# Expert loop of the grouped MoE: the second half of the final layer norm is moved into the next pass, and the Pool row transfers are reordered to match

A Trainium2 kernel in raw Bass, reviewed for correctness before it was run.

## The reference

~~~python
import jax, jax.numpy as jnp
from jax import lax
import numpy as np
D_MODEL = 1024
BATCH = 1
SEQ = 512
DEPTH = 1
RWKV_HEADS = 8
RWKV_HEAD_DIM = 64
RWKV_WIDTH = RWKV_HEADS * RWKV_HEAD_DIM
DECAY_LORA = 32
ICLR_LORA = 32
VRES_LORA = 32
GATE_LORA = 96
SGU_GROUPS = 4
SGU_WIDTH = 256
SGU_CHUNK = 128
CONV_WIDTH = 256
CONV_KERNEL = 31
N_BRANCHES = 3
OFF_R = 0
OFF_K = OFF_R + RWKV_WIDTH
OFF_V = OFF_K + RWKV_WIDTH
OFF_WL = OFF_V + RWKV_WIDTH
OFF_AL = OFF_WL + DECAY_LORA
OFF_GL = OFF_AL + ICLR_LORA
RWKV_COLS = OFF_GL + GATE_LORA
OFF_SGU = RWKV_COLS
OFF_CONV = OFF_SGU + 2 * SGU_WIDTH
OFF_GATE = OFF_CONV + 2 * CONV_WIDTH
IN_COLS = OFF_GATE + N_BRANCHES * D_MODEL
OFF_VRES = IN_COLS
N_EXPERTS = 32
N_GROUPS = 4
EXPERTS_PER_GROUP = N_EXPERTS // N_GROUPS
TOP_K = 2
D_EXPERT = 512
EXPERT_BLOCK = 256
ALPHA = (2 * DEPTH) ** 0.25
BETA = (8 * DEPTH) ** -0.25
LN_EPS = 1e-5
GN_EPS = 64e-5
kernel_name = 'hybrid_rwkv7_sgu_conformer_grouped_moe'
def layer_norm(x, g, b):
    xf = x.astype(jnp.float32)
    mu = jnp.mean(xf, axis=-1, keepdims=True)
    var = jnp.mean(jnp.square(xf - mu), axis=-1, keepdims=True)
    return ((xf - mu) * lax.rsqrt(var + LN_EPS)).astype(x.dtype) * g + b
def token_shift_mix(p, mu):
    prev = jnp.pad(p, ((0, 0), (1, 0), (0, 0)))[:, :-1]
    return p + (prev - p) * mu
def wkv7_scan(r, decay, k, v, a, b):
    bsz, _, h, n = r.shape
    def step(state, inp):
        r_t, w_t, k_t, v_t, a_t, b_t = inp
        sa = jnp.einsum('bhvk,bhk->bhv', state, a_t)
        state = (state * w_t[:, :, None, :] + sa[..., None] * b_t[:, :, None, :]
                 + v_t[..., None] * k_t[:, :, None, :])
        return state, jnp.einsum('bhvk,bhk->bhv', state, r_t)
    xs = tuple(jnp.moveaxis(t, 1, 0) for t in (r, decay, k, v, a, b))
    _, y = lax.scan(step, jnp.zeros((bsz, h, n, n), jnp.float32), xs)
    return jnp.moveaxis(y, 0, 1)
def rwkv7_branch(r, k, v, wl, al, gl, w0, w_up, a0, a_up, g_up, k_k, k_a, r_k, gn_g, gn_b, w_o):
    f32 = jnp.float32
    bsz, seq, _ = r.shape
    def heads(t):
        return t.astype(f32).reshape(bsz, seq, RWKV_HEADS, RWKV_HEAD_DIM)
    w_log = -jax.nn.softplus(-(w0 + jnp.tanh(wl) @ w_up)) - 0.5
    decay = jnp.exp(-jnp.exp(heads(w_log)))
    iclr = jax.nn.sigmoid(a0 + al @ a_up)
    gate = jax.nn.sigmoid(gl) @ g_up
    kk = heads(k * k_k)
    kk = kk / jnp.maximum(jnp.sqrt(jnp.sum(kk * kk, axis=-1, keepdims=True)), 1e-12)
    kh = heads(k * (1 + (iclr - 1) * k_a))
    rh, vh, ah = heads(r), heads(v), heads(iclr)
    y = wkv7_scan(rh, decay, kh, vh, -kk, kk * ah)
    mu = jnp.mean(y, axis=-1, keepdims=True)
    var = jnp.mean(jnp.square(y - mu), axis=-1, keepdims=True)
    hn = (RWKV_HEADS, RWKV_HEAD_DIM)
    yn = (y - mu) * lax.rsqrt(var + GN_EPS) * gn_g.astype(f32).reshape(hn) + gn_b.astype(f32).reshape(hn)
    bonus = jnp.sum(rh * kh * r_k.astype(f32), axis=-1, keepdims=True) * vh
    out = (yn + bonus).reshape(bsz, seq, RWKV_WIDTH).astype(r.dtype) * gate
    return out @ w_o
def sgu_branch(pb, ln_g, ln_b, w_s, b_s, w_o):
    z = jax.nn.gelu(pb, approximate=False)
    u, v = z[..., :SGU_WIDTH], z[..., SGU_WIDTH:]
    v = layer_norm(v, ln_g, ln_b)
    bsz, seq, _ = v.shape
    vg = v.reshape(bsz, seq // SGU_CHUNK, SGU_CHUNK, SGU_GROUPS, SGU_WIDTH // SGU_GROUPS)
    causal = jnp.tril(jnp.ones((SGU_CHUNK, SGU_CHUNK), dtype=bool))
    w_c = jnp.where(causal, w_s, 0)
    mixed = jnp.einsum('gpq,bcqgd->bcpgd', w_c, vg) + jnp.transpose(b_s)[:, :, None]
    return (u * mixed.reshape(bsz, seq, SGU_WIDTH)) @ w_o
def conv_branch(pc, dw_kernel, dw_bias, ln_g, ln_b, w_o):
    h = pc[..., :CONV_WIDTH] * jax.nn.sigmoid(pc[..., CONV_WIDTH:])
    h = lax.conv_general_dilated(
        h, dw_kernel[:, None, :], window_strides=(1,), padding=[(CONV_KERNEL - 1, 0)],
        dimension_numbers=('NWC', 'WIO', 'NWC'), feature_group_count=CONV_WIDTH) + dw_bias
    h = jax.nn.silu(layer_norm(h, ln_g, ln_b))
    return h @ w_o
def grouped_moe(x, router_w, router_b, w_gate, w_up, w_down):
    bsz, seq, d = x.shape
    t = bsz * seq
    xf = x.reshape(t, d)
    scores = jax.nn.sigmoid((xf @ router_w).astype(jnp.float32))
    sel = (scores + router_b.astype(jnp.float32)).reshape(t, N_GROUPS, EXPERTS_PER_GROUP)
    group_score = jnp.sum(lax.top_k(sel, TOP_K)[0], axis=-1)
    grp = jnp.argmax(group_score, axis=-1)
    sel_in = jnp.take_along_axis(sel, grp[:, None, None], axis=1)[:, 0]
    _, local = lax.top_k(sel_in, TOP_K)
    expert = grp[:, None] * EXPERTS_PER_GROUP + local
    gate = jnp.take_along_axis(scores, expert, axis=1)
    gate = gate / jnp.sum(gate, axis=-1, keepdims=True)
    tk = t * TOP_K
    flat_e = expert.reshape(tk)
    flat_tok = jnp.repeat(jnp.arange(t, dtype=jnp.int32), TOP_K)
    flat_g = gate.reshape(tk)
    order = jnp.argsort(flat_e)
    e_sorted = flat_e[order]
    counts = jnp.bincount(flat_e, length=N_EXPERTS)
    padded = (counts + EXPERT_BLOCK - 1) // EXPERT_BLOCK * EXPERT_BLOCK
    pad_end = jnp.cumsum(padded)
    pad_start = pad_end - padded
    start = jnp.cumsum(counts) - counts
    dest = pad_start[e_sorted] + jnp.arange(tk, dtype=jnp.int32) - start[e_sorted]
    n_blocks = (tk + EXPERT_BLOCK - 1) // EXPERT_BLOCK + N_EXPERTS
    rows = n_blocks * EXPERT_BLOCK
    buf_tok = jnp.full((rows,), t, jnp.int32).at[dest].set(flat_tok[order])
    buf_gate = jnp.zeros((rows,), jnp.float32).at[dest].set(flat_g[order])
    block_expert = jnp.clip(
        jnp.searchsorted(pad_end, jnp.arange(n_blocks, dtype=jnp.int32) * EXPERT_BLOCK, side='right'),
        0, N_EXPERTS - 1)
    xb = jnp.take(xf, buf_tok, axis=0, mode='fill', fill_value=0).reshape(n_blocks, EXPERT_BLOCK, d)
    def expert_block(args):
        xblk, e = args
        h = jax.nn.silu(xblk @ w_gate[e]) * (xblk @ w_up[e])
        return h @ w_down[e]
    yb = lax.map(expert_block, (xb, block_expert)).reshape(rows, d)
    y = jnp.zeros((t, d), yb.dtype).at[buf_tok].add(yb * buf_gate[:, None].astype(yb.dtype), mode='drop')
    return y.reshape(bsz, seq, d)
def setup_inputs(seed: int = 0) -> dict:
    key = jax.random.key(seed)
    ks = iter(jax.random.split(key, 48))
    def nrm(shape, scale):
        return jax.random.normal(next(ks), shape, jnp.float32) * scale
    def uni(shape, lo, hi):
        return jax.random.uniform(next(ks), shape, jnp.float32, lo, hi)
    d, L = D_MODEL, DEPTH
    return {
        'x': nrm((BATCH, SEQ, d), 1.0),
        'w_in_first': nrm((d, IN_COLS), d ** -0.5),
        'w_in_rest': nrm((L - 1, d, IN_COLS + VRES_LORA), d ** -0.5),
        'rwkv_mu': uni((L, RWKV_COLS), 0.0, 1.0),
        'rwkv_mu_vres': uni((L - 1, VRES_LORA), 0.0, 1.0),
        'rwkv_w0': uni((L, RWKV_WIDTH), -5.0, 0.0),
        'rwkv_w_up': nrm((L, DECAY_LORA, RWKV_WIDTH), 0.5 * DECAY_LORA ** -0.5),
        'rwkv_a0': nrm((L, RWKV_WIDTH), 0.5),
        'rwkv_a_up': nrm((L, ICLR_LORA, RWKV_WIDTH), 0.5 * ICLR_LORA ** -0.5),
        'rwkv_g_up': nrm((L, GATE_LORA, RWKV_WIDTH), GATE_LORA ** -0.5),
        'rwkv_v0': nrm((L - 1, RWKV_WIDTH), 0.5),
        'rwkv_v_up': nrm((L - 1, VRES_LORA, RWKV_WIDTH), 0.5 * VRES_LORA ** -0.5),
        'rwkv_k_k': 0.85 + nrm((L, RWKV_WIDTH), 0.1),
        'rwkv_k_a': 1.0 + nrm((L, RWKV_WIDTH), 0.1),
        'rwkv_r_k': nrm((L, RWKV_HEADS, RWKV_HEAD_DIM), 0.1),
        'rwkv_gn_g': 1.0 + nrm((L, RWKV_WIDTH), 0.1),
        'rwkv_gn_b': nrm((L, RWKV_WIDTH), 0.01),
        'rwkv_w_o': nrm((L, RWKV_WIDTH, d), BETA * RWKV_WIDTH ** -0.5),
        'sgu_ln_g': 1.0 + nrm((L, SGU_WIDTH), 0.1),
        'sgu_ln_b': nrm((L, SGU_WIDTH), 0.01),
        'sgu_w': nrm((L, SGU_GROUPS, SGU_CHUNK, SGU_CHUNK), SGU_CHUNK ** -0.5),
        'sgu_b': 1.0 + nrm((L, SGU_GROUPS, SGU_CHUNK), 0.1),
        'sgu_w_o': nrm((L, SGU_WIDTH, d), BETA * SGU_WIDTH ** -0.5),
        'conv_dw': nrm((L, CONV_KERNEL, CONV_WIDTH), CONV_KERNEL ** -0.5),
        'conv_db': nrm((L, CONV_WIDTH), 0.01),
        'conv_ln_g': 1.0 + nrm((L, CONV_WIDTH), 0.1),
        'conv_ln_b': nrm((L, CONV_WIDTH), 0.01),
        'conv_w_o': nrm((L, CONV_WIDTH, d), BETA * CONV_WIDTH ** -0.5),
        'w_out': nrm((L, d, d), BETA * d ** -0.5),
        'ln1_g': 1.0 + nrm((L, d), 0.1),
        'ln1_b': nrm((L, d), 0.01),
        'router_w': nrm((d, N_EXPERTS), d ** -0.5),
        'router_b': nrm((N_EXPERTS,), 0.01),
        'moe_w_gate': nrm((L, N_EXPERTS, d, D_EXPERT), d ** -0.5),
        'moe_w_up': nrm((L, N_EXPERTS, d, D_EXPERT), d ** -0.5),
        'moe_w_down': nrm((L, N_EXPERTS, D_EXPERT, d), BETA * D_EXPERT ** -0.5),
        'ln2_g': 1.0 + nrm((L, d), 0.1),
        'ln2_b': nrm((L, d), 0.01),
    }
def reference(x, w_in_first, w_in_rest, rwkv_mu, rwkv_mu_vres, rwkv_w0, rwkv_w_up, rwkv_a0, rwkv_a_up,
              rwkv_g_up, rwkv_v0, rwkv_v_up, rwkv_k_k, rwkv_k_a, rwkv_r_k, rwkv_gn_g, rwkv_gn_b, rwkv_w_o,
              sgu_ln_g, sgu_ln_b, sgu_w, sgu_b, sgu_w_o, conv_dw, conv_db, conv_ln_g, conv_ln_b, conv_w_o,
              w_out, ln1_g, ln1_b, router_w, router_b, moe_w_gate, moe_w_up, moe_w_down, ln2_g, ln2_b):
    v_first = None
    for l in range(DEPTH):
        w_in = w_in_first if l == 0 else w_in_rest[l - 1]
        proj = x @ w_in
        pa = token_shift_mix(proj[..., :RWKV_COLS], rwkv_mu[l])
        r = pa[..., OFF_R:OFF_K]
        k = pa[..., OFF_K:OFF_V]
        v = pa[..., OFF_V:OFF_WL]
        wl = pa[..., OFF_WL:OFF_AL]
        al = pa[..., OFF_AL:OFF_GL]
        gl = pa[..., OFF_GL:RWKV_COLS]
        if l == 0:
            v_first = v
        else:
            vl = token_shift_mix(proj[..., OFF_VRES:], rwkv_mu_vres[l - 1])
            v = v + (v_first - v) * jax.nn.sigmoid(rwkv_v0[l - 1] + vl @ rwkv_v_up[l - 1])
        o_a = rwkv7_branch(r, k, v, wl, al, gl, rwkv_w0[l], rwkv_w_up[l], rwkv_a0[l], rwkv_a_up[l],
                           rwkv_g_up[l], rwkv_k_k[l], rwkv_k_a[l], rwkv_r_k[l], rwkv_gn_g[l], rwkv_gn_b[l],
                           rwkv_w_o[l])
        o_b = sgu_branch(proj[..., OFF_SGU:OFF_CONV], sgu_ln_g[l], sgu_ln_b[l], sgu_w[l], sgu_b[l], sgu_w_o[l])
        o_c = conv_branch(proj[..., OFF_CONV:OFF_GATE], conv_dw[l], conv_db[l], conv_ln_g[l], conv_ln_b[l],
                          conv_w_o[l])
        gates = jax.nn.sigmoid(proj[..., OFF_GATE:IN_COLS])
        merged = (gates[..., :D_MODEL] * o_a + gates[..., D_MODEL:2 * D_MODEL] * o_b
                  + gates[..., 2 * D_MODEL:] * o_c)
        x = layer_norm(ALPHA * x + merged @ w_out[l], ln1_g[l], ln1_b[l])
        moe_out = grouped_moe(x, router_w, router_b, moe_w_gate[l], moe_w_up[l], moe_w_down[l])
        x = layer_norm(ALPHA * x + moe_out, ln2_g[l], ln2_b[l])
    return x
_drawn_inputs = setup_inputs
def setup_inputs(seed=0):
    import zlib
    import numpy as np
    out = dict(_drawn_inputs(seed))
    spreads = {}
    factors = {'rwkv_w_up': 6.498,
     'rwkv_k_k': 3.744,
     'rwkv_gn_g': 2.758,
     'rwkv_gn_b': 24.944,
     'sgu_ln_g': 2.783,
     'sgu_ln_b': 22.682,
     'sgu_b': 2.94,
     'conv_db': 11.387,
     'conv_ln_b': 24.618,
     'ln2_b': 5.462,
     'conv_ln_g': 2.712}
    for name, (base, spread) in spreads.items():
        noise = np.random.default_rng([zlib.crc32(name.encode()), seed]).standard_normal(out[name].shape)
        drawn = base * np.exp(spread * noise) if base else spread * noise
        out[name] = __import__('jax').numpy.asarray(drawn.astype(out[name].dtype))
    for name, factor in factors.items():
        out[name] = (out[name] * factor).astype(out[name].dtype)
    return out
~~~

## The kernel before

This version passed the check below.

Parts that the change does not touch are left out, as marked.

~~~python
from contextlib import ExitStack
import numpy as np
import concourse.bass as bass
from concourse import mybir
F32 = mybir.dt.float32
I32 = mybir.dt.int32
U32 = mybir.dt.uint32
ALU = mybir.AluOpType
ACT = mybir.ActivationFunctionType
AX_X = mybir.AxisListType.X
ADD, SUB, MUL, MAX = ALU.add, ALU.subtract, ALU.mult, ALU.max
P = 128
T, D = 512, 1024
KT = D // P
TT = T // P
HD = 64
RW = 512
HP = RW // P
LORA_W, LORA_A, LORA_G = 32, 32, 96
SGU = 256
CONV, TAPS = 256, 31
OFF_WL = 3 * RW
OFF_GL = OFF_WL + LORA_W + LORA_A
OFF_SGU = OFF_GL + LORA_G
OFF_CONV = OFF_SGU + 2 * SGU
OFF_GATE = OFF_CONV + 2 * CONV
ALPHA = 2 ** 0.25
LN_EPS, GN_EPS = 1e-5, 64e-5
DECAY_SCALE = float(np.exp(-0.5))
N_EXP, GROUPS, TOPK, FE = 32, 4, 2, 512
PER_GROUP = N_EXP // GROUPS
SLOTS = 64
MORE = T * TOPK // SLOTS - 1
PASSES = N_EXP + MORE + 1
GU = KT * 2 * FE
WD = FE // P * D
CHUNK = 2 * 2 * FE
NCH = (GU + WD) // CHUNK
BIG = 1e30
MU, W0, A0, KK_, KA_, RK_, GNG, GNB, CDB, CLG, CLB, CDW = 0, 14, 18, 22, 26, 30, 34, 38, 42, 44, 46, 48
N_PAR = CDW + 2 * TAPS
CONSTS = {}
# ... lines 43 to 72 left out
TABLE = constant_table()
FILL = {"prep": 13, "turned": 2, "scores": 5, "solve": 1, "chain": 1, "y": 3, "var": 0}
EARLY_FILL = {"v_norm": 8, "conv_sum": 8, "conv_sq": 4, "conv_norm": 12}
CHUNKS = T // HD
GATE_TILES, EARLY = 3 * D // P, 4
PAIR_GATES = (GATE_TILES - EARLY) // HP
# ... lines 79 to 92 left out
TILES = column_tiles()
RING = 4
V_TILES = (4, 5)
# ... lines 96 to 101 left out
class Gates:
    def __init__(self):
        self.done = 0
    def step(self, n):
        first = self.done
        self.done += n
        return range(first, self.done)
def phase_of_gate(g):
    if g < EARLY:
        return 12 + g
    pair, n = divmod(g - EARLY, PAIR_GATES)
    return 12 + EARLY + (3 + PAIR_GATES) * pair + 3 + n
def program(nc, x_tok, xT, w_in, par, table, lora, rows, sgu_b, sgu_wT, w_o, w_out, router_w, zeros, w_gu, w_down, out):
    with ExitStack() as ctx:
        def sb(name, shape, dt=F32):
            return ctx.enter_context(nc.sbuf_tensor(name, shape, dt))
        def sem(name):
            return ctx.enter_context(nc.semaphore(name))
# ... lines 120 to 130 left out
        ARENA = 23100
        arena = sb("arena", [P, ARENA])
        pass_sb = sb("pass_sb", [P, T + FE // 2])
        half_rs = sb("half_rs", [P, 4])
        proj = ctx.enter_context(nc.psum_tensor("proj", [P, 2, T], F32))
        bank = ctx.enter_context(nc.psum_tensor("bank", [P, 6, T], F32))
# ... lines 137 to 141 left out
        CLG_S, GNG_S, EPS_CONV, EPS_GN, MU_LATE = N_PAR, N_PAR + 2, N_PAR + 6, N_PAR + 7, N_PAR + 8
        WL, HALF = (slice(0, LORA_W + LORA_A), slice(P // 2, P // 2 + LORA_W + LORA_A)), T // 2
# ... lines 144 to 154 left out
        PADDED = T + TAPS - 1
# ... lines 156 to 177 left out
        KS, VS = (slice(0, HD), slice(HD, P)), (slice(HD, P), slice(0, HD))
# ... lines 179 to 181 left out
        V, AK = (per_chunk(HD) for _ in range(2))
        BR, KR = (per_chunk(P) for _ in range(2))
        L16, L16T, LX, ZT = (per_chunk(HD) for _ in range(4))
        E, ET = (arena[:, at:at + T].rearrange("p (h j n) -> p h j n", h=2, j=TT) for at in (8 * T, 10 * T))
# ... lines 186 to 199 left out
        SETS = 4
# ... lines 201 to 218 left out
        x_now, ln2_g, ln2_b = (bank[:, 5, :], bank[:, 4, :]), proj[:, 0, :], proj[:, 1, :]
        pair = bank[:, 3, FE // 2:FE // 2 + 2]
        at = CONSTS["ident_twice"][0] + CONSTS["ident_twice"][1]
        y_e, y_low = const[:, at:at + T], const[:, at + T:at + 2 * T]
# ... lines 223 to 239 left out
        idx_tab, up_tab, low_tab, idx_now, up_now, low_now, out_now, more_i, extra_i, first_i = (
            late("raw", raw_flat, n).bitcast(I32) for n in (PASSES, PASSES, PASSES, 1, 1, 1, 1, 1, N_EXP, N_EXP))
        warm = late("raw", raw_flat, 3)
        at = place["raw"]
        x2 = raw_flat[:, at:at + T]
# ... lines 245 to 249 left out
        x1_dram = nc.dram_tensor("x1_rows", (T * 2, D // 2), F32).ap()
        y_dram = nc.dram_tensor("y_rows", (T * 2, D // 2), F32).ap()
# ... lines 252 to 294 left out
        s_low, s_up, s_outidx = sem("lower_index_ready"), sem("upper_index_ready"), sem("out_index_ready")
        s_xeTp, s_xeT, s_hp, s_silu, s_h, s_hTp, s_hT, s_yp, s_ye, s_yst, s_ylow = map(
            sem, ["xeT_psum", "xeT_out", "h_psum", "silu_ready", "h_ready", "hT_psum", "hT_out", "ye_psum", "ye_ready",
                  "lower_rows_stored", "lower_rows_in"])
        s_stat, s_pair, s_dev, s_root, s_x2 = map(sem, ["half_stats", "pair_stats_psum", "deviation_in", "deviation", "x2_ready"])
        s_base, s_sum, s_gains = sem("lower_rows_summed"), sem("rows_summed"), sem("gains_in_psum")
        s_norm2, s_y0 = sem("last_norm_steps"), sem("lower_rows_zeroed")
        block = ctx.enter_context(nc.Block())
# ... lines 303 to 375 left out
        def _(pool):
# ... lines 377 to 416 left out
                pool.tensor_tensor(merged[:, m, :], mtmp[:, 0, :], mtmp[:, 2, :], ADD).then_inc(s_merged, 1)
            pool.memset(xe, 0.0).then_inc(s_xe0, 1)
            pool.wait_ge(s_xe0, 1)
            pool.wait_ge(s_x1st, 16 * TT)
            pool.wait_ge(s_tab, 1)
            last_half_row = pool.to_reg(2 * T - 1)
            def gather(p):
                pool.tensor_copy(idx_now[:, 0:1], idx_tab[:, bass.ds(p, 1)]).then_inc(s_idx, 1)
                pool.wait_ge(s_idx, p + 1)
                pool.sem_inc(s_begun, 1)
                pool.indirect_dma_start(xe, None, x1_dram, bass.IndirectOffsetOnAxis(ap=idx_now[:, 0:1], axis=0),
                                        bounds_check=last_half_row, oob_is_err=False).then_inc(s_xe, 16)
            def next_tokens(p):
                pool.wait_ge(s_xe, p * 16 + 16)
                pool.wait_ge(s_xeTp, p + 1)
                pool.wait_ge(s_xnow, p + 1)
                gather(p + 1)
            def lower_rows(p, first=False):
                pool.tensor_copy(up_now[:, 0:1], up_tab[:, bass.ds(p, 1)]).then_inc(s_up, 1)
                pool.wait_ge(s_up, p + 1)
                if not first:
                    pool.wait_ge(s_yst, p * 16)
                pool.sem_inc(s_begun, 1)
                pool.indirect_dma_start(y_low, None, y_dram, bass.IndirectOffsetOnAxis(ap=up_now[:, 0:1], axis=0),
                                        bounds_check=last_half_row, oob_is_err=False).then_inc(s_ylow, 16)
            def scatter_lower(p):
                pool.tensor_copy(low_now[:, 0:1], low_tab[:, bass.ds(p, 1)]).then_inc(s_low, 1)
                pool.wait_ge(s_low, p + 1)
                pool.wait_ge(s_ye, p + 2)
                pool.sem_inc(s_begun, 1)
                pool.indirect_dma_start(y_dram, bass.IndirectOffsetOnAxis(ap=low_now[:, 0:1], axis=0), y_e, None,
                                        bounds_check=last_half_row, oob_is_err=False).then_inc(s_yst, 16)
            def scatter_out(p, first=False):
                if not first:
                    pool.wait_ge(s_ost, p * 16)
                pool.tensor_copy(out_now[:, 0:1], up_tab[:, bass.ds(p, 1)]).then_inc(s_outidx, 1)
                pool.wait_ge(s_outidx, p + 1)
                pool.wait_ge(s_x2, p + 1)
                pool.sem_inc(s_begun, 1)
                pool.indirect_dma_start(out_dram, bass.IndirectOffsetOnAxis(ap=out_now[:, 0:1], axis=0), x2, None,
                                        bounds_check=last_half_row, oob_is_err=False).then_inc(s_ost, 16)
            def one_pass(p, first=False):
                next_tokens(p + 1)
                scatter_lower(p)
                scatter_out(p, first)
                pool.wait_ge(s_ylow, p * 16 + 16)
                lower_rows(p + 1)
            gather(0)
            pool.wait_ge(s_more, 1)
            pool.memset(y_low, 0.0).then_inc(s_xe0, 1)
            next_tokens(0)
            pool.wait_ge(s_xe0, 2)
            pool.wait_ge(s_y0, 16 * (T // SLOTS))
            lower_rows(0, first=True)
            one_pass(0, first=True)
            with pool.Fori(1, N_EXP - 1) as i:
                one_pass(i)
            more = pool.value_load(more_i[0:1, 0:1], min_val=0, max_val=MORE)
            with pool.If(more > 0):
                with pool.Fori(0, more) as i:
                    one_pass(i + (N_EXP - 1))
            scatter_out(more + (N_EXP - 1))
            pool.wait_ge(s_ost, more * 16 + 16 * N_EXP)
            pool.wait_ge(s_yst, more * 16 + 16 * (N_EXP - 1))
            pool.wait_ge(s_ylow, more * 16 + 16 * N_EXP)
            pool.wait_ge(s_xe, more * 16 + 16 * (N_EXP + 1))
        @block.scalar
        def _(act):
            act.dma_start(par_sb[:, 0:N_PAR], par).then_inc(s_par, 16)
            act.dma_start(par_sb[WL[1], MU_LATE:MU_LATE + 2], par[WL[0], MU + 12:MU + 14]).then_inc(s_par, 16)
            state_ = {"phase": 0, "raw": 0, "seq": 0}
            def take(out, func, rows_=P, **kw):
                ph = state_["phase"]
                act.wait_ge(s_proj, ph + 1)
                n = SGU if 4 <= ph < 8 else T
                act.activation(out, proj[0:rows_, ph % 2, 0:n], func, **kw).then_inc(s_projfree, 1)
                state_["phase"] += 1
            def take_raw(rows_=P):
                n = state_["raw"]
                if n == 0:
                    act.wait_ge(s_pads, 2)
                if n >= 2:
                    act.wait_ge(s_rawfree, n - 1)
                ph = state_["phase"]
                act.wait_ge(s_proj, ph + 1)
                act.activation(raw[0:rows_, n % 2, 1:T + 1], proj[0:rows_, ph % 2, :], ACT.Copy).then_inc(s_projfree, 1)
                state_["phase"] += 1
                state_["raw"] += 1
            for i in range(2):
                take(conv_val[:, i, :], ACT.Copy)
            for i in range(2):
# ... lines 508 to 527 left out
            act.wait_ge(s_vstat, 1)
            act.activation(sgu_rs, sgu_rs, ACT.Sqrt).then_inc(s_vroot, 1)
            evac_gates(EARLY_FILL["v_norm"])
            act.wait_ge(s_lora, 2)
# ... lines 532 to 539 left out
            act.wait_ge(s_convvar, 1)
            act.activation(conv_rs, bank[:, 1, :], ACT.Sqrt, bias=par_col(EPS_CONV)).then_inc(s_convroot, 1)
            for i in range(2):
                act.wait_ge(s_convn, i + 1)
                act.wait_ge(s_scaled, 1)
                act.activation(conv_out[:, i, :], conv_sq[:, i, :], ACT.Silu, bias=par_col(CLB + i),
                               scale=par_col(CLG_S + i)).then_inc(s_convout, 1)
            evac_gates(EARLY_FILL["conv_norm"])
            act.wait_ge(s_early, 1)
            for hp in range(HP):
                take_raw()
                take_raw()
                act.wait_ge(s_z, hp + 1)
                act.activation(decay.rearrange("p (i t) -> p i t", i=2), bank[:, 0:2, 0:HALF], ACT.Sigmoid, bias=par_col(W0 + hp)).then_inc(s_decay, 1)
                act.activation(iclr.rearrange("p (i t) -> p i t", i=2), bank[:, 4:6, 0:HALF], ACT.Sigmoid, bias=par_col(A0 + hp)).then_inc(s_iclr, 1)
                act.wait_ge(s_cumlog, hp + 1)
                act.activation(cum, inv, ACT.Exp, scale=-DECAY_SCALE)
                act.activation(inv, inv, ACT.Exp, scale=DECAY_SCALE).then_inc(s_cum, 1)
                take_raw()
                act.wait_ge(s_ss, hp + 1)
                act.activation(norm, bank[:, 2, :], ACT.Sqrt).then_inc(s_norm, 1)
                evac_gates(FILL["prep"])
                act.wait_ge(s_tr, 4 * hp + 1)
# ... lines 563 to 568 left out
                evac_gates(FILL["turned"])
                evac_gates(FILL["scores"])
                def out(stage, *copies):
                    for g in range(2):
                        act.wait_ge(s_dm, 22 * hp + 2 * (stage - 1) + g + 1)
                        for dst, b in copies:
                            d = dst(g)
                            n = d.shape[-1]
                            ins = act.activation(d, bank[:, 3 * g + b, 0:TT * n].rearrange("p (j n) -> p j n", j=TT), ACT.Copy)
                        ins.then_inc(s_da, 1)
                out(1, (lambda g: E[:, g], 0))
                out(2, (lambda g: L16[:, g], 0))
                out(3, (lambda g: X0[:, g, :, VS[g]], 1))
                evac_gates(FILL["solve"])
                out(4, (lambda g: E[:, g], 0))
                for n in (4, 5):
                    evac_gates(FILL["solve"])
                out(6, (lambda g: E[:, g], 1))
                out(7, (lambda g: Y0[:, g], 0))
                out(8, (lambda g: L16T[:, g], 1))
                for n in (8, 9):
                    evac_gates(FILL["solve"])
                out(10, (lambda g: Y1[:, g], 0))
                evac_gates(FILL["chain"] * (CHUNKS - 1))
                act.wait_ge(s_ymm, hp + 1)
                act.activation(ysq, bank[:, 3, :], ACT.Square).then_inc(s_yc, 1)
                evac_gates(FILL["y"])
                act.wait_ge(s_var, hp + 1)
                act.activation(yrs, bank[:, 1, :], ACT.Sqrt, bias=par_col(EPS_GN)).then_inc(s_yroot, 1)
                evac_gates(FILL["var"])
            for c in range(TT + 1):
                if c < TT:
                    act.wait_ge(s_lnvar, c + 1)
                    act.activation(ln_rs[:, c:c + 1], ln_rs[:, c:c + 1], ACT.Sqrt).then_inc(s_lnroot, 1)
                if c:
                    act.wait_ge(s_x1Tp, c)
                    b = 2 * ((c - 1) % 2)
                    act.activation(x1T[:, (c - 1) % 2, :, :], bank[:, b:b + 2, :].rearrange("p b (k t) -> p (b k) t", k=4), ACT.Copy).then_inc(s_x1T, 1)
                    act.dma_start(x1_dram.rearrange("(t h) d -> t (h d)", h=2)[(c - 1) * P:c * P, :], x1[:, c - 1, :]).then_inc(s_x1st, 16)
            act.wait_ge(s_scp, 1)
            act.activation(scores[:, :, :], bank[:, 4, 0:TT * N_EXP].rearrange("p (c e) -> p c e", c=TT), ACT.Sigmoid).then_inc(s_score, 1)
            def keep_rows(p, n):
                act.wait_ge(s_xe, p * 16 + 16)
                act.activation(x_now[n], xe, ACT.Copy, scale=ALPHA).then_inc(s_xnow, 1)
            def one_pass(p, n, first=False):
                act.activation(warm[:, 1:2], warm[:, 0:1], ACT.Silu)
                act.wait_ge(s_hp, p + 1)
                act.activation(h_e, bank[:, 0, 0:FE // 2], ACT.Silu).then_inc(s_silu, 1)
                act.wait_ge(s_base, p + (2 if n is None else 1))
                keep_rows(p + 1, 0 if n is None else 1 - n)
                if first:
                    act.wait_ge(s_gains, 1)
                else:
                    act.wait_ge(s_yst, p * 16)
                    act.wait_ge(s_sum, p)
                act.wait_ge(s_yp, p + 2)
                act.activation(y_e, bank[:, 1, :], ACT.Copy, scale=gate_tab[:, bass.ds(p, 1)]).then_inc(s_ye, 1)
                act.activation(warm[:, 2:3], warm[:, 0:1], ACT.Sqrt)
                act.wait_ge(s_dev, p + 1)
                act.activation(half_rs[:, 2:3], pair[:, 1:2], ACT.Sqrt, bias=half_rs[:, 1:2], scale=0.5).then_inc(s_root, 1)
            act.wait_ge(s_more, 1)
            act.sem_inc(s_ye, 1)
            keep_rows(0, 0)
            one_pass(0, 0, first=True)
            one_pass(1, 1)
            with act.Fori(1, N_EXP // 2) as i:
                for n in range(2):
                    one_pass(act.snap(i * 2 + n, min_val=2, max_val=N_EXP - 1), n)
            more = act.value_load(more_i[0:1, 0:1], min_val=0, max_val=MORE)
            with act.If(more > 0):
                with act.Fori(0, more) as i:
                    one_pass(i + N_EXP, None)
        @block.vector
        def _(dve):
            seq = {"n": 0, "raw": 0}
            def then(ins):
                seq["n"] += 1
                ins.then_inc(s_dve, 1)
                dve.wait_ge(s_dve, seq["n"])
            dve.wait_ge(s_par, 32)
            dve.tensor_scalar(par_sb[:, CLG_S:CLG_S + 2], par_sb[:, CLG:CLG + 2], CONV ** 0.5, None, MUL)
            dve.memset(par_sb[:, EPS_CONV:EPS_CONV + 1], CONV * LN_EPS)
            dve.memset(par_sb[:, EPS_GN:EPS_GN + 1], HD * GN_EPS)
            dve.tensor_scalar(par_sb[:, GNG_S:GNG_S + 4], par_sb[:, GNG:GNG + 4], HD ** 0.5, None, MUL).then_inc(s_scaled, 1)
            dve.wait_ge(s_scaled, 1)
            dve.wait_ge(s_projfree, 4)
            dve.wait_ge(s_pads, 2)
            for i in range(2):
                dve.tensor_tensor(conv_in[:, i, TAPS - 1:PADDED], conv_val[:, i, :], conv_gate[:, i, :], MUL).then_inc(s_convin, 1)
            dve.wait_ge(s_convin, 2)
            for tap in range(TAPS):
                for i in range(2):
                    src, w = conv_in[:, i, tap:tap + T], par_col(CDW + TAPS * i + tap)
                    if tap >= 1:
                        dve.wait_ge(s_convacc, 2 * tap + i - 1)
                    if tap == 0:
                        ins = dve.tensor_scalar(conv_acc[:, i, :], src, w, par_col(CDB + i), MUL, ADD)
                    else:
                        ins = dve.scalar_tensor_tensor(conv_acc[:, i, :], src, w, conv_acc[:, i, :], MUL, ADD)
                    ins.then_inc(s_convacc, 1)
            def shift(dst, mu, rows_=P, done=None):
                n = seq["raw"]
                seq["raw"] += 1
                ph = 10 + n if n < 2 else 12 + EARLY + (3 + PAIR_GATES) * ((n - 2) // 3) + (n - 2) % 3
                dve.wait_ge(s_projfree, ph + 1)
                now, before = raw[0:rows_, n % 2, 1:T + 1], raw[0:rows_, n % 2, 0:T]
                then(dve.tensor_tensor(dst, before, now, SUB))
                dve.scalar_tensor_tensor(dst, dst, par_sb[0:rows_, MU + mu:MU + mu + 1], now, MUL, ADD).then_inc(s_rawfree, 1)
            dve.wait_ge(s_projfree, 8)
            for c in range(TT):
                ins = dve.bn_stats(sgu_stat[:, c, :], sgu_v[:, c, :])
            then(ins)
            for c in range(TT):
                ins = dve.bn_aggr(sgu_mv[:, c, :], sgu_stat[:, c, :])
            then(ins)
            dve.tensor_scalar(sgu_rs, sgu_mv[:, :, 1], LN_EPS, None, ADD).then_inc(s_vstat, 1)
            dve.wait_ge(s_vroot, 1)
# ... lines 686 to 853 left out
            NG = TT * GROUPS
            dve.memset(warm, 0.0)
            dve.memset(chosen[:, 0, :], 0.0)
            dve.wait_ge(s_score, 1)
# ... lines 858 to 873 left out
            GATE_, RANK, QUOT, BASE, PASS_, LEFT, TMP, ROW = range(2, 10)
# ... lines 875 to 885 left out
            KC = TOPK * TT
# ... lines 887 to 912 left out
            EXTRA, INCL, FIRST, ZERO = range(4)
            NM = T // SLOTS - 1
# ... lines 915 to 929 left out
            def over_passes(v):
                return v.unsqueeze(2).broadcast_to([P, KC, PASSES])
            then(dve.tensor_tensor(pass_hot[:, :, 0, :], bc("iota", KC, PASSES), over_passes(small[:, PASS_, :]), ALU.is_equal))
            dve.tensor_tensor(pass_hot[:, :, 1, :], pass_hot[:, :, 0, :], over_passes(small[:, ROW, :]), MUL)
            then(dve.tensor_tensor(pass_hot[:, :, 2, :], pass_hot[:, :, 0, :], over_passes(small[:, GATE_, :]), MUL))
            dve.tensor_tensor(pass_hot[:, :, 0, :], pass_hot[:, :, 0, :], over_passes(C("half_row")), MUL)
            for n in range(0, KC, 2):
                dve.tensor_tensor(slot_hot[:, n:n + 2, :], C("slot_iota").unsqueeze(1).broadcast_to([P, 2, P]),
                                  small[:, RANK, n:n + 2].unsqueeze(2).broadcast_to([P, 2, P]), ALU.is_equal).then_inc(s_hot, 1)
            dve.wait_ge(s_tabp, 1)
            tab = bank[:, 4, 0:3 * PASSES].rearrange("p (i q) -> p i q", i=3)
            dve.tensor_copy(gate_tab[:, :], tab[:, 2, :])
            dve.tensor_scalar(half_rs[:, 0:1], C("half"), 4.0 * T, None, ADD)
            dve.tensor_scalar(idx_tab[:, :], tab[:, 0, :], C("half"), 4.0 * T, ADD, ADD).then_inc(s_tab, 1)
            dve.tensor_scalar(up_tab[:, :], tab[:, 1, :], C("half"), 4.0 * T, ADD, ADD)
            lower = chosen[:, :, :].rearrange("p c e -> p (c e)")[:, 0:PASSES]
            then(dve.tensor_copy(lower, tab[:, 1, :]))
            then(dve.tensor_tensor(lower, tab[:, 0, :], lower, SUB))
            then(dve.tensor_scalar(low_tab[:, :], lower, half_rs[:, 0:1], None, ADD))
            dve.tensor_copy(more_i[:, :], count[:, INCL, N_EXP - 1:N_EXP]).then_inc(s_more, 1)
            dve.wait_ge(s_more, 1)
            def products(p):
                dve.wait_ge(s_hp, p + 1)
                dve.wait_ge(s_silu, p + 1)
                dve.tensor_tensor(h_e, h_e, bank[:, 0, FE // 2:FE], MUL).then_inc(s_h, 1)
                turned(p + 1)
                dve.wait_ge(s_hTp, p + 1)
                dve.tensor_copy(hT, bank[:, 3, 0:FE // 2].rearrange("p (c s) -> p c s", c=2)).then_inc(s_hT, 1)
            half_mv = ln_mv[:, 0, :]
            mean, dev_in, root = half_rs[:, 0:1], half_rs[:, 1:2], half_rs[:, 2:3]
            def finish(p, n, first=False):
                dve.wait_ge(s_xnow, p + 1)
                dve.wait_ge(s_ylow, p * 16 + 16)
                if not first:
                    dve.wait_ge(s_ost, p * 16)
                dve.tensor_tensor(x2, x_now[n], y_low, ADD).then_inc(s_base, 1)
                dve.wait_ge(s_base, p + 2)
                dve.wait_ge(s_ye, p + 2)
                dve.tensor_tensor(x2, x2, y_e, ADD).then_inc(s_sum, 1)
                dve.wait_ge(s_sum, p + 1)
                dve.bn_stats(ln_stat[:, 0, 0:6], x2).then_inc(s_norm2, 1)
                dve.wait_ge(s_norm2, p * 4 + 1)
                dve.memset(half_rs[:, 3:4], 0.0)
                dve.bn_aggr(half_mv, ln_stat[:, 0, 0:6]).then_inc(s_stat, 1)
                dve.wait_ge(s_pair, p + 2)
                dve.tensor_scalar(mean, pair[:, 0:1], 0.5, None, MUL)
                dve.scalar_tensor_tensor(dev_in, pair[:, 0:1], -0.5, half_mv[:, 0:1], MUL, ADD).then_inc(s_norm2, 1)
                dve.wait_ge(s_norm2, p * 4 + 2)
                dve.tensor_scalar(dev_in, dev_in, dev_in, LN_EPS, MUL, ADD).then_inc(s_dev, 1)
                dve.scalar_tensor_tensor(x2, x2, mean, ln2_g, SUB, MUL).then_inc(s_norm2, 1)
                dve.wait_ge(s_root, p + 1)
                dve.reciprocal(root, root).then_inc(s_norm2, 1)
                dve.wait_ge(s_norm2, p * 4 + 4)
                dve.scalar_tensor_tensor(x2, x2, root, ln2_b, MUL, ADD).then_inc(s_x2, 1)
            def turned(p):
                dve.wait_ge(s_xeTp, p + 1)
                dve.tensor_copy(xeT, bank[:, 2, :].rearrange("p (c s) -> p c s", c=4)).then_inc(s_xeT, 1)
            turned(0)
            dve.sem_inc(s_base, 1)
            dve.sem_inc(s_stat, 1)
            products(0)
            dve.wait_ge(s_lnback, 64)
            dve.tensor_copy(ln2_g, y_e)
            dve.tensor_copy(ln2_b, x2).then_inc(s_gains, 1)
            dve.wait_ge(s_gains, 1)
            finish(0, 0, first=True)
            products(1)
            finish(1, 1)
            with dve.Fori(1, N_EXP // 2) as i:
                for n in range(2):
                    p = dve.snap(i * 2 + n, min_val=2, max_val=N_EXP - 1)
                    products(p)
                    finish(p, n)
            more = dve.value_load(more_i[0:1, 0:1], min_val=0, max_val=MORE)
            with dve.If(more > 0):
                with dve.Fori(0, more) as i:
                    products(i + N_EXP)
                    finish(i + N_EXP, 0)
        @block.tensor
        def _(pe):
            st = {"phase": 0, "tile": 0}
            def open_phase():
                ph = st["phase"]
                st["phase"] += 1
                if ph >= 2:
                    pe.wait_ge(s_projfree, ph - 1)
                return ph % 2
            def tile_in():
                n = st["tile"]
                st["tile"] += 1
                pe.wait_ge(s_win[n % RING], 16 * (n // RING + (n % RING >= 2)))
                return n % RING
            def channels(w=P):
                slot, b = tile_in(), open_phase()
                for k in range(KT):
                    ins = pe.matmul(proj[0:w, b, :], ring[:, slot, k, 0:w], xT_sb[:, k, :], start=(k == 0), stop=(k == KT - 1))
                ins.then_inc(s_proj, 1)
            for k in range(KT):
                if k % 2 == 0:
                    pe.wait_ge(s_x[k // 2], 48)
                for b in range(2):
                    ins = pe.matmul(proj[:, b, :], ring[:, b, k, :], xT_sb[:, k, :], start=(k == 0), stop=(k == KT - 1))
                    if k == KT - 1:
                        ins.then_inc(s_proj, 1)
            st["phase"], st["tile"] = 2, 2
            for _ in range(2):
                channels()
            slot = tile_in()
            tile_in()
            for c in range(TT):
                b = open_phase()
                for k in range(KT):
                    ins = pe.matmul(proj[:, b, 0:SGU], xT_sb[:, k, c * P:(c + 1) * P],
                                    ring[:, slot:slot + 2, k, :], start=(k == 0), stop=(k == KT - 1))
                ins.then_inc(s_proj, 1)
            for _ in range(2):
                channels()
            slot, b = tile_in(), open_phase()
            for k in range(KT):
                for half, t0 in zip(WL, (0, HALF - 1)):
                    ins = pe.matmul(proj[half, b, 0:T // 2 + (t0 > 0)], ring[:, slot, k, 0:LORA_W + LORA_A],
                                    xT_sb[:, k, t0:HALF * (1 + (t0 > 0))], start=(k == 0), stop=(k == KT - 1))
            ins.then_inc(s_proj, 1)
# ... lines 1053 to 1086 left out
            for hp in range(HP):
# ... lines 1088 to 1130 left out
                fill(FILL["scores"])
                def stage(acts, dves, products, more=0):
                    for g in range(2):
                        if acts:
# ... lines 1135 to 1142 left out
                        ins.then_inc(s_dm, 1)
                    fill(more)
                more = FILL["solve"]
                pe.wait_ge(s_scev, 3 * hp + 1)
                stage(0, 0, lambda g: [(0, L16T[:, g], L16[:, g]), (1, L16[:, g], L16T[:, g])])
                pe.wait_ge(s_scev, 3 * hp + 3)
                stage(1, 1, lambda g: [(0, ET[:, g], E[:, g]), (2, E[:, g], ZT[:, g])])
                for g in range(2):
# ... lines 1151 to 1159 left out
                    ins.then_inc(s_dm, 1)
                fill(more)
                stage(3, 3, lambda g: [(0, L16[:, g], ZT[:, g])], more)
                stage(4, 0, lambda g: [(2, L16[:, g], E[:, g])], more)
                stage(0, 4, lambda g: [(2, LX[:, g], ZT[:, g]), (1, ZT[:, g], LX[:, g])])
                stage(0, 0, lambda g: [(0, ZT[:, g], X0[:, g])])
                stage(5, 5, lambda g: [(1, ET[:, g], E[:, g])], more)
                stage(7, 0, lambda g: [(2, L16T[:, g], L16[:, g])], more)
                stage(6, 6, lambda g: [(0, L16[:, g], Y0[:, g])])
                for g in range(2):
# ... lines 1170 to 1233 left out
                for k in range(KT):
                    ins = pe.matmul(bank[:, 4, c * N_EXP:(c + 1) * N_EXP], x1T[:, c % 2, k, :], rw_sb[:, k, :],
                                    start=(k == 0), stop=(k == KT - 1))
                if c == TT - 1:
                    ins.then_inc(s_scp, 1)
            pe.wait_ge(s_wout, 16)
            pe.wait_ge(s_projfree, st["phase"])
            mix(0)
            pe.wait_ge(s_m3, KT)
            pe.wait_ge(s_rw, 32)
            for c in range(TT):
                if c + 1 < TT:
                    mix(c + 1)
                if c:
                    router(c - 1)
                turn_x1(c)
            router(TT - 1)
            pe.wait_ge(s_chosen, 1)
            for n in range(TT + 1, 1, -1):
                pe.matmul(bank[:, 5, (TT + 1 - n) * N_EXP:(TT + 1) * N_EXP], C("ones"), chosen[:, 0:n, :], start=(n == TT + 1), stop=False)
            pe.matmul(bank[:, 5, 0:TT * N_EXP], C("earlier"), chosen[:, 1:, :], start=False, stop=True).then_inc(s_rank, 1)
            for n in range(TOPK * TT):
                if n % 2 == 0:
                    pe.wait_ge(s_hot, n // 2 + 1)
                if n == 0:
                    pe.wait_ge(s_score, 1)
                ins = pe.matmul(bank[:, 4, 0:3 * PASSES], slot_hot[:, n, :], pass_hot[:, n, :, :], start=(n == 0), stop=(n == TOPK * TT - 1))
            ins.then_inc(s_tabp, 1)
            pe.wait_ge(s_tab, 1)
            def turn(p):
                pe.wait_ge(s_xe, p * 16 + 16)
                pe.wait_ge(s_xeT, p)
                for c in range(4):
                    ins = pe.transpose(bank[:, 2, c * P:(c + 1) * P], xe[:, c * P:(c + 1) * P], C("ident"))
                ins.then_inc(s_xeTp, 1)
            def pair_stats(p):
                pe.wait_ge(s_stat, p + 1)
                for h in range(2):
                    ins = pe.matmul(pair[SLOTS * h:SLOTS * h + SLOTS, :], C("ident_twice"), ln_mv[:, 0, :], start=True, stop=True)
                ins.then_inc(s_pair, 1)
            def one_pass(p, b, loads, last):
                pe.wait_ge(s_xeT, p + 1)
                gu = [v.rearrange("p (k h n) -> p k h n", k=2, h=2) for v in w_chunk[b][0:4]]
                for k in range(KT):
                    if k == 4:
                        pair_stats(p)
                    if k % 2 == 0:
                        pe.wait_ge(s_w[b][k // 2], loads)
                    for h in range(2):
                        ins = pe.matmul(bank[SLOTS * h:SLOTS * h + SLOTS, 0, :], xeT[:, k % 4, SLOTS * (k // 4):SLOTS * (k // 4) + SLOTS],
                                        gu[k // 2][:, k % 2, h, :], start=(k == 0), stop=(k == KT - 1))
                    if k == KT - 1:
                        ins.then_inc(s_hp, 1)
                    elif k % 2 == 1 and last:
                        ins.then_inc(s_used, 1)
                turn(p + 1)
                pe.wait_ge(s_h, p + 1)
                for c in range(2):
                    ins = pe.transpose(bank[:, 3, c * P:(c + 1) * P], h_e[:, c * P:(c + 1) * P], C("ident"))
                ins.then_inc(s_hTp, 1)
                if last:
                    pe.sem_inc(s_used, 1)
                pe.wait_ge(s_hT, p + 1)
                pe.wait_ge(s_ye, p + 1)
                wd = [v.rearrange("p (f h n) -> p f h n", f=2, h=2) for v in w_chunk[b][4:6]]
                for f in range(4):
                    if f % 2 == 0:
                        pe.wait_ge(s_w[b][4 + f // 2], loads)
                    for h in range(2):
                        ins = pe.matmul(bank[SLOTS * h:SLOTS * h + SLOTS, 1, :], hT[:, f % 2, SLOTS * (f // 2):SLOTS * (f // 2) + SLOTS],
                                        wd[f // 2][:, f % 2, h, :], start=(f == 0), stop=(f == 3))
                    if f == 1 and last:
                        ins.then_inc(s_used, 1)
                ins.then_inc(s_yp, 1)
            turn(0)
            pe.wait_ge(s_first, 1)
            pe.sem_inc(s_yp, 1)
            def expert(e, b, loads):
                extra = pe.value_load(extra_i[0:1, bass.ds(e, 1)], min_val=0, max_val=MORE)
                first = pe.value_load(first_i[0:1, bass.ds(e, 1)], min_val=0, max_val=PASSES - 2)
                pe.wait_ge(s_yp, first + 1)
                pe.sem_inc(s_used, 1)
                with pe.If(extra > 0):
                    with pe.Fori(0, extra) as n:
                        one_pass(first + n, b, loads, False)
                one_pass(first + extra, b, loads, True)
            with pe.Fori(0, N_EXP // SETS) as i:
                for b in range(SETS):
                    expert(pe.snap(i * SETS + b, min_val=0, max_val=N_EXP - 1), b, i * 16 + 16)
            pe.wait_ge(s_more, 1)
            more = pe.value_load(more_i[0:1, 0:1], min_val=0, max_val=MORE)
            pair_stats(more + N_EXP)
def tiles_of(v):
    return v.reshape(-1, P).T
def kernel(**inputs):
    import concourse.bacc as bacc
    from concourse.bass_utils import run_bass_kernel_spmd
    a = {k: np.asarray(v) for k, v in inputs.items()}
    mu = a["rwkv_mu"][0]
    cols = [tiles_of(mu[0:3 * RW])]
    for at, n in ((OFF_WL, LORA_W + LORA_A), (OFF_GL, LORA_G)):
# ... lines 1335 to 1365 left out
    for name, v in arrays.items():
        arrays[name] = v = np.ascontiguousarray(v)
        aps.append(nc.dram_tensor(name, v.shape, mybir.dt.from_np(v.dtype), kind="ExternalInput").ap())
    out = nc.dram_tensor("out", (T, D), F32, kind="ExternalOutput").ap()
# ... lines 1370 to 1373 left out
~~~

## The change

Each expert pass used to end with a serial chain across the Vector, Tensor and Scalar engines: half-row statistics, pair sum, square root, normalise. The change splits `finish` at the statistics and runs the rest as `normed(p - 1)` after `products(p)`. The matching Scalar step becomes `deviation(p - 1)`, and `pair_stats(p)` moves behind `turn(p + 1)`. Pool now fetches the next lower rows as soon as `s_base` shows `y_low` was consumed, and only then waits for the finished rows, so the norm's latency hides behind the next expert's matmuls.

~~~diff
--- before.py
+++ after.py
@@ -457,11 +457,12 @@
                                         bounds_check=last_half_row, oob_is_err=False).then_inc(s_ost, 16)
             def one_pass(p, first=False):
                 next_tokens(p + 1)
                 scatter_lower(p)
+                pool.wait_ge(s_ylow, p * 16 + 16)
+                pool.wait_ge(s_base, p + 2)
+                lower_rows(p + 1)
                 scatter_out(p, first)
-                pool.wait_ge(s_ylow, p * 16 + 16)
-                lower_rows(p + 1)
             gather(0)
             pool.wait_ge(s_more, 1)
             pool.memset(y_low, 0.0).then_inc(s_xe0, 1)
             next_tokens(0)
@@ -609,8 +610,12 @@
             act.activation(scores[:, :, :], bank[:, 4, 0:TT * N_EXP].rearrange("p (c e) -> p c e", c=TT), ACT.Sigmoid).then_inc(s_score, 1)
             def keep_rows(p, n):
                 act.wait_ge(s_xe, p * 16 + 16)
                 act.activation(x_now[n], xe, ACT.Copy, scale=ALPHA).then_inc(s_xnow, 1)
+            def deviation(p):
+                act.activation(warm[:, 2:3], warm[:, 0:1], ACT.Sqrt)
+                act.wait_ge(s_dev, p + 1)
+                act.activation(half_rs[:, 2:3], pair[:, 1:2], ACT.Sqrt, bias=half_rs[:, 1:2], scale=0.5).then_inc(s_root, 1)
             def one_pass(p, n, first=False):
                 act.activation(warm[:, 1:2], warm[:, 0:1], ACT.Silu)
                 act.wait_ge(s_hp, p + 1)
                 act.activation(h_e, bank[:, 0, 0:FE // 2], ACT.Silu).then_inc(s_silu, 1)
@@ -620,13 +625,12 @@
                     act.wait_ge(s_gains, 1)
                 else:
                     act.wait_ge(s_yst, p * 16)
                     act.wait_ge(s_sum, p)
+                if not first:
+                    deviation(p - 1)
                 act.wait_ge(s_yp, p + 2)
                 act.activation(y_e, bank[:, 1, :], ACT.Copy, scale=gate_tab[:, bass.ds(p, 1)]).then_inc(s_ye, 1)
-                act.activation(warm[:, 2:3], warm[:, 0:1], ACT.Sqrt)
-                act.wait_ge(s_dev, p + 1)
-                act.activation(half_rs[:, 2:3], pair[:, 1:2], ACT.Sqrt, bias=half_rs[:, 1:2], scale=0.5).then_inc(s_root, 1)
             act.wait_ge(s_more, 1)
             act.sem_inc(s_ye, 1)
             keep_rows(0, 0)
             one_pass(0, 0, first=True)
@@ -637,8 +641,9 @@
             more = act.value_load(more_i[0:1, 0:1], min_val=0, max_val=MORE)
             with act.If(more > 0):
                 with act.Fori(0, more) as i:
                     one_pass(i + N_EXP, None)
+            deviation(more + (N_EXP - 1))
         @block.vector
         def _(dve):
             seq = {"n": 0, "raw": 0}
             def then(ins):
@@ -970,8 +975,9 @@
                 dve.bn_stats(ln_stat[:, 0, 0:6], x2).then_inc(s_norm2, 1)
                 dve.wait_ge(s_norm2, p * 4 + 1)
                 dve.memset(half_rs[:, 3:4], 0.0)
                 dve.bn_aggr(half_mv, ln_stat[:, 0, 0:6]).then_inc(s_stat, 1)
+            def normed(p):
                 dve.wait_ge(s_pair, p + 2)
                 dve.tensor_scalar(mean, pair[:, 0:1], 0.5, None, MUL)
                 dve.scalar_tensor_tensor(dev_in, pair[:, 0:1], -0.5, half_mv[:, 0:1], MUL, ADD).then_inc(s_norm2, 1)
                 dve.wait_ge(s_norm2, p * 4 + 2)
@@ -993,19 +999,23 @@
             dve.tensor_copy(ln2_b, x2).then_inc(s_gains, 1)
             dve.wait_ge(s_gains, 1)
             finish(0, 0, first=True)
             products(1)
+            normed(0)
             finish(1, 1)
             with dve.Fori(1, N_EXP // 2) as i:
                 for n in range(2):
                     p = dve.snap(i * 2 + n, min_val=2, max_val=N_EXP - 1)
                     products(p)
+                    normed(p - 1)
                     finish(p, n)
             more = dve.value_load(more_i[0:1, 0:1], min_val=0, max_val=MORE)
             with dve.If(more > 0):
                 with dve.Fori(0, more) as i:
                     products(i + N_EXP)
+                    normed(i + (N_EXP - 1))
                     finish(i + N_EXP, 0)
+            normed(more + (N_EXP - 1))
         @block.tensor
         def _(pe):
             st = {"phase": 0, "tile": 0}
             def open_phase():
@@ -1274,10 +1284,8 @@
             def one_pass(p, b, loads, last):
                 pe.wait_ge(s_xeT, p + 1)
                 gu = [v.rearrange("p (k h n) -> p k h n", k=2, h=2) for v in w_chunk[b][0:4]]
                 for k in range(KT):
-                    if k == 4:
-                        pair_stats(p)
                     if k % 2 == 0:
                         pe.wait_ge(s_w[b][k // 2], loads)
                     for h in range(2):
                         ins = pe.matmul(bank[SLOTS * h:SLOTS * h + SLOTS, 0, :], xeT[:, k % 4, SLOTS * (k // 4):SLOTS * (k // 4) + SLOTS],
@@ -1286,8 +1294,9 @@
                         ins.then_inc(s_hp, 1)
                     elif k % 2 == 1 and last:
                         ins.then_inc(s_used, 1)
                 turn(p + 1)
+                pair_stats(p)
                 pe.wait_ge(s_h, p + 1)
                 for c in range(2):
                     ins = pe.transpose(bank[:, 3, c * P:(c + 1) * P], h_e[:, c * P:(c + 1) * P], C("ident"))
                 ins.then_inc(s_hTp, 1)
~~~

## The check

The check is the build for the chip, then a run in the instruction-level simulator with its race detector on. The run must end, and the outputs must be finite and agree with the reference within bounds. The ways it can end:

A. it passes
B. a data race: two accesses to the same memory (SBUF, PSUM or DRAM) that nothing orders, a PSUM bank conflict among them
C. a semaphore race: a wait that different increments can meet, or an increment or clear that is not ordered with a wait and can change what the wait sees
D. deadlock or hang: instructions wait on each other for ever, whether the build finds the cycle, the simulator stops, or the run times out
E. NaN or inf turns up in an output or on the way
F. wrong values: finite, but they differ from the reference by more than the check allows
G. a read of memory that was never written or still holds another tile's data, or an access out of bounds
H. the build refuses the kernel: no space, an operand or instruction that the hardware rules do not allow, or a check of the builder such as low-precision accumulation
I. the chip stops the program with an error

## The review, before the run

**Progress with no extra passes (`more` = 0).**
- Pool blocks in `scatter_out(p-1)` until `s_x2` ≥ p, which now comes from `normed(p-1)` after `products(p)`.
- `products(p)` needs `s_xeTp` ≥ p+2, so gather p+1 must have been issued. `next_tokens(p)` issues it earlier in the same Pool pass.
- `normed(p-1)` needs `s_pair` ≥ p+1 from `pair_stats(p)`. That waits for `s_stat` ≥ p+1, given by `finish(p-1)`, which is earlier on Vector.
- `s_root` ≥ p comes from `deviation(p-1)`. Scalar reaches it after `s_base` ≥ p+1, `s_xe`, `s_yst` ≥ 16p and `s_sum` ≥ p, all available by then.
- `finish(p)` needs `s_ost` ≥ 16p and `s_ylow` ≥ 16p+16. Both DMAs are issued in Pool pass p-1. No cycle.

**Tail.** `normed(31)` wants `s_pair` ≥ 33, and `pair_stats` runs 33 times (0 to 32). The last one needs `s_stat` ≥ 33, which is one initial increment plus 32. `scatter_out(31)` wants `s_x2` ≥ 32. The totals match.

**`s_norm2`.** `normed(p-1)` brings it to 4p before `finish(p)` waits for 4p+1. The order products, normed, finish keeps this exact.

**`y_low`.** Read by the `x_now[n]` + `y_low` add and overwritten by `lower_rows(p+1)`. The new `pool.wait_ge(s_base, p + 2)` orders them, replacing the order once given by `s_x2`.

**Pool indices and `y_dram`.** `up_now` is protected by `s_ylow`, `low_now` by the `s_yst` wait inside `lower_rows`, and `out_now` by `s_ost`. `lower_rows(p+1)` against `scatter_lower(p+1)` has no new overlap: in passes with a fixed `n` no wait separated them before, and their rows are disjoint.

**Bank 3.** `pair` shares it with the transposed h.
- `pair` is now read after the h transposes of the same pass. The Trainium skill (PSUM — Partial Sum Buffer) says a first matmul clears flags, not data, so columns 256–257 survive.
- Vector copies `hT` after `s_hTp`, then reads `pair`. Scalar reads it after `s_dev`.
- The next Tensor write, `pair_stats(p+1)`, needs `s_stat` ≥ p+2, which follows both reads. No collision.

**`half_rs`, `ln_mv`, `x2`.** `bn_aggr` of pass p follows the `s_pair` and `s_root` waits of `normed(p-1)`. `x2` is rewritten only after `s_ost` ≥ 16p. Safe.

**`x_now`.** In the main loop, Scalar overwrites the other buffer after `s_base` ≥ p+1. Safe.

**Least trusted place: the extra-pass loop, `one_pass(i + N_EXP, None)`.**
- Here Scalar waits `act.wait_ge(s_base, p + (2 if n is None else 1))`, so 34 at p = 32. After `finish(31)`, `s_base` is 33.
- The 34th increment is in `finish(32)`, which now follows `normed(31)`.
- `normed(31)` waits for `s_root` ≥ 32. Only `deviation(31)` gives it, and that sits behind Scalar's wait for 34.
- This is a closed cycle. Any run with `more` > 0 hangs. The old order did not have it, because `deviation` of pass 31 ran in pass 31.

**Is it reached?** `more` > 0 needs an expert with over 64 tokens; the mean is 1024/32 = 32.
- The branches' nonzero means (SGU about 0.83 per feature, conv about 0.87) leave a shared part of roughly 2.7% of x1's variance, so a per-expert logit shift near 0.16.
- `router_b` adds about 0.07 to 0.1 in logit units. With a sensitivity near 1.6, the spread of log load is about 0.3.
- With sampling noise the fullest expert probably lands around 55 to 65. Exceeding 64 has perhaps a 25 to 30% chance on one draw.
- The fault is real, but these inputs probably do not execute it.

**Other checks.** The arithmetic is unchanged. Activation table warm-ups still precede Silu and Sqrt. Shapes and dtypes are untouched. `s_begun` still gets four increments per pass; any waiter is in omitted code.

A 0.61, B 0.04, C 0.01, D 0.30, E 0.005, F 0.015, G 0.005, H 0.01, I 0.005

Forecast: A

## The result

The version deadlocked.

~~~text
DeadlockException: Deadlock detected!
simulate(): machine quiescent with 14 timeline(s) still parked — deadlock:
  core 0 I-2443: parked on SemWait { wait: SyncWait { sync_type: semaphore, id: 245, ant_name: Some("deviation"), wait_mode: sem_ge_reg, wait_value: None, wait_reg: Some("DVE_tmp_2440") }, receive_overhead_ns: 7 }
  core 0 I-2445: parked on DeviceAcquire { device: Engine { engine: DVE, component: WAIT_STAGE }, role: OTHER, parts: DeviceParts { mask: 65535, mode: 0 } }
  core 0 I-5617: parked on DeviceAcquire { device: Engine { engine: PE, component: WAIT_STAGE }, role: OTHER, parts: DeviceParts { mask: 65535, mode: 0 } }
  core 0 I-5617: parked on SemWait { wait: SyncWait { sync_type: semaphore, id: 242, ant_name: Some("half_stats"), wait_mode: sem_ge_reg, wait_value: None, wait_reg: Some("PE_tmp_5614") }, receive_overhead_ns: 29 }
  core 0 I-5618: parked on DeviceAcquire { device: Engine { engine: PE, component: WAIT_STAGE }, role: OTHER, parts: DeviceParts { mask: 65535, mode: 0 } }
  core 0 I-5623: parked on DeviceAcquire { device: Engine { engine: PE, component: WAIT_STAGE }, role: OTHER, parts: DeviceParts { mask: 65535, mode: 0 } }
  core 0 I-5631: parked on SemWait { wait: SyncWait { sync_type: semaphore, id: 97, ant_name: Some("barrier_Pool_Activation_PE_DVE_SP_release"), wait_mode: sem_ge_imm, wait_value: Some(1), wait_reg: None }, receive_overhead_ns: 0 }
  core 0 I-5682: parked on SemWait { wait: SyncWait { sync_type: semaphore, id: 247, ant_name: Some("lower_rows_summed"), wait_mode: sem_ge_reg, wait_value: None, wait_reg: Some("Activation_tmp_1216") }, receive_overhead_ns: 4 }
  core 0 I-726: parked on SemWait { wait: SyncWait { sync_type: semaphore, id: 246, ant_name: Some("x2_ready"), wait_mode: sem_ge_reg, wait_value: None, wait_reg: Some("Pool_tmp_663") }, receive_overhead_ns: 8 }
  Core 0: DVE waits for ACT, ACT waits for DVE.
  The program has branches, so an instruction said to be still to come may never run.
  Core 0: DVE is stuck at I-2443 (Reciprocal, kernel.py:987): deviation (Sem245) is 31 and must be >= 32. ACT I-1233 (Activation, kernel.py:617) would add 1, but comes 6 instructions after I-5682, where ACT is stuck; 1 more instruction would add to it.
  Core 0: ACT is stuck at I-5682 (FusedRegOps, just before kernel.py:613): lower_rows_summed (Sem247) is 33 and must be >= 34. DVE I-2455 (TensorTensor, kernel.py:970) would add 1, but comes 5 instructions after I-2443, where DVE is stuck.
[cut]
~~~

## The repair

A later version passed the same check. Against the failing version:

~~~diff
--- before.py
+++ after.py
@@ -605,34 +605,37 @@
                     act.wait_ge(s_x1Tp, c)
                     b = 2 * ((c - 1) % 2)
                     act.activation(x1T[:, (c - 1) % 2, :, :], bank[:, b:b + 2, :].rearrange("p b (k t) -> p (b k) t", k=4), ACT.Copy).then_inc(s_x1T, 1)
                     act.dma_start(x1_dram.rearrange("(t h) d -> t (h d)", h=2)[(c - 1) * P:c * P, :], x1[:, c - 1, :]).then_inc(s_x1st, 16)
             act.wait_ge(s_scp, 1)
             act.activation(scores[:, :, :], bank[:, 4, 0:TT * N_EXP].rearrange("p (c e) -> p c e", c=TT), ACT.Sigmoid).then_inc(s_score, 1)
             def keep_rows(p, n):
                 act.wait_ge(s_xe, p * 16 + 16)
                 act.activation(x_now[n], xe, ACT.Copy, scale=ALPHA).then_inc(s_xnow, 1)
-            def deviation(p):
-                act.activation(warm[:, 2:3], warm[:, 0:1], ACT.Sqrt)
+            def deviation(p, early=False):
+                if not early:
+                    act.activation(warm[:, 2:3], warm[:, 0:1], ACT.Sqrt)
                 act.wait_ge(s_dev, p + 1)
                 act.activation(half_rs[:, 2:3], pair[:, 1:2], ACT.Sqrt, bias=half_rs[:, 1:2], scale=0.5).then_inc(s_root, 1)
             def one_pass(p, n, first=False):
                 act.activation(warm[:, 1:2], warm[:, 0:1], ACT.Silu)
                 act.wait_ge(s_hp, p + 1)
                 act.activation(h_e, bank[:, 0, 0:FE // 2], ACT.Silu).then_inc(s_silu, 1)
+                if n is None:
+                    deviation(p - 1, early=True)
                 act.wait_ge(s_base, p + (2 if n is None else 1))
                 keep_rows(p + 1, 0 if n is None else 1 - n)
                 if first:
                     act.wait_ge(s_gains, 1)
                 else:
                     act.wait_ge(s_yst, p * 16)
                     act.wait_ge(s_sum, p)
-                if not first:
+                if not first and n is not None:
                     deviation(p - 1)
                 act.wait_ge(s_yp, p + 2)
                 act.activation(y_e, bank[:, 1, :], ACT.Copy, scale=gate_tab[:, bass.ds(p, 1)]).then_inc(s_ye, 1)
             act.wait_ge(s_more, 1)
             act.sem_inc(s_ye, 1)
             keep_rows(0, 0)
             one_pass(0, 0, first=True)
             one_pass(1, 1)
             with act.Fori(1, N_EXP // 2) as i:
~~~

## Which parts matter

Each of these was run through the same check:

- only the part of the repair at lines 614 to 615 (from `def deviation(p):`) of the failing version: deadlocked, as before
- only the part of the repair at lines 629 to 629 (from `if not first:`) of the failing version: deadlocked, as before
- the repair without its part at lines 622 to 622 (from `act.wait_ge(s_base, p + (2 if n is None else 1))`) of the failing version: deadlocked, as before
- the repair without its part at lines 629 to 629 (from `if not first:`) of the failing version: failed with a data race ("RaceCondition: Single-core race (core 0) / WRITE(raw) without proper synchronization with prior op WRITE(raw) which is Activation instruction #371, but this WRITE is only synchronized with Activation instructions through #369. / Prior Instruction I-1233 : ACT Activation wait:S[rows_summed]>=R[Activation_tmp_1216] out=[dt.float32@raw_set+263:[[1026, 128], [1, 1]]] in=[dt.float32@raw_set+261:[[1026, 128], [1, 1]], 0, 1, 0] func=ActivationFunctionType.Sqrt ")

## Why

**The fault.** In the extra-pass path, Scalar's new order and Vector's new order each wait for a step that the other reaches later. For p = 32, the first trip of the extra loop:

- Scalar `one_pass(i + N_EXP, None)` runs, in order: the Silu of pass 32, `act.wait_ge(s_base, p + (2 if n is None else 1))`, `keep_rows`, the `s_yst` and `s_sum` waits, and only then `deviation(p - 1)`, which raises `s_root`.
- Vector runs `products(i + N_EXP)`, then `normed(i + (N_EXP - 1))`, then `finish(i + N_EXP, 0)`. `normed(31)` contains `dve.wait_ge(s_root, p + 1)`. `finish(32)` holds the next increment of `s_base`.

`s_base` starts with one `dve.sem_inc(s_base, 1)` and gains one per `finish`. After passes 0 to 31 it is 33, and Scalar wants 32 + 2 = 34. `s_root` has had `deviation(0)` to `deviation(30)`, so it is 31, and `normed(31)` wants 32.

Vector stands before `finish(32)` and waits for a `deviation(31)` that lies behind Scalar's wait. Scalar stands before `deviation(31)` and waits for `finish(32)`. The tool prints these values: "deviation (Sem245) is 31 and must be >= 32" and "lower_rows_summed (Sem247) is 33 and must be >= 34".

The Pool wait on `x2_ready` and the Tensor wait on `half_stats` are downstream. `s_x2` comes at the end of `normed`, and the next `s_stat` comes in `finish(32)`.

**Why only there.** Passes with a fixed `n` alternate `x_now` buffers and wait for p + 1, which `finish(p - 1)` supplies before `normed(p - 1)`. The extra loop reuses `x_now[0]`, so it must wait until `finish(p)` has read it. Before the change, `deviation(p)` ran inside pass p, ahead of the next pass's wait, so the p + 2 wait was harmless.

**The repair.** For `n is None` it calls `deviation(p - 1, early=True)` before the `s_base` wait and skips the later call. `deviation(31)` then stands behind pass 32's `s_hp` wait and its own wait for `s_dev` ≥ 32, which `normed(31)` raises before its `s_root` wait. Vector goes on to `finish(32)`, and `s_base` reaches 34. This cures the cycle and leaves the buffer-protecting wait in place.

**What the part runs show.**

- The call before the wait is the cure: without it, the other parts still deadlock.
- The `n is not None` condition alone deadlocks, because it leaves extra passes with no `deviation` call inside them.
- The condition is still needed. Without it the later call runs as well, a second `s_root` increment per extra pass by the code, and the run ends in a race. The prior write named is a Sqrt from `raw_set+261` to `raw_set+263`. That fits the warm-up `warm[:, 2:3]` from `warm[:, 0:1]`.
- The `early` parameter alone changes nothing. Leaving only it out was not run.

**Not settled.** The later writer of that race is not printed. In code order, for a single extra pass, it could be the warm-up in the tail `deviation`. The value of `more` is not printed either. One extra pass fits the Tensor wait on `half_stats`: a second would stop in `turn(34)` first, since Pool, parked on `x2_ready`, never issues that gather.

Whether the early call needs to drop its warm-up, and whether either version passes when no expert exceeds 64 tokens, was not run.

## On a chip

Yes. By the code, the two engines would wait on semaphores that neither can raise, so any run with `more` above zero would hang. The Trainium skill's page "Debugging Trainium Hangs" lists an unsatisfiable set of semaphore waits as a cause of kernel hangs. No chip run is shown.

## The review in hindsight

The review named the cause exactly. It quoted the `s_base` wait, placed `deviation(31)` behind it and `normed(31)` ahead of `finish(32)`, gave the target 34 against 33, and concluded "Any run with `more` > 0 hangs." The tool prints the same two semaphores and the same `s_base` numbers.

It then chose another letter. The step that went wrong is "The fault is real, but these inputs probably do not execute it." That rested on a chain of rough figures: a shared variance of 2.7%, a sensitivity near 1.6, a log-load spread of about 0.3. No line of the code or reference states any of them. Its own estimate of the fullest expert, "around 55 to 65", straddles the limit `SLOTS = 64`, so the suspicion was left open.

The routing result cannot be read off the code. The reference does show a router whose bias only shifts the selection and that enforces no balance among 32 experts, and the kernel carries a whole path for `more > 0`. With a proven cycle and a reach estimate that straddles the threshold, D deserved more than 0.30.

The progress argument for the ordinary passes and the count of the `s_norm2` steps showed no fault in the run.

## What to carry to other kernels

When a step is deferred by one loop trip, re-derive the wait order separately for every variant of the loop body, above all the rarely taken one with fewer buffers. A wait for "this trip's consumer" must not stand ahead of the deferred step that the same consumer's engine needs first. If a cycle is proven on a data-dependent path, a rough estimate that the data will not reach it does not close it.
